# A change to a kernel

A Trainium2 kernel in raw Bass. Each change is traced through the code before it is run; then its result is given, and at the end why.

## The inputs

From the reference program:

~~~python
D_MODEL = 2048
BATCH = 1
SEQ = 256
DEPTH = 2
EPS = 1e-6
LRU_HEADS = 12
LRU_HEAD_DIM = 128
LRU_WIDTH = LRU_HEADS * LRU_HEAD_DIM
CONV_WIDTH = 4
LRU_C = 8.0
DIL_PATTERNS = ((128, 1), (512, 4), (2048, 16))
N_DIL = 3
ATT_HEADS_PER_GROUP = 4
ATT_HEAD_DIM = 128
ATT_HEADS = N_DIL * ATT_HEADS_PER_GROUP
ATT_WIDTH = ATT_HEADS * ATT_HEAD_DIM
ATT_OUT = ATT_HEADS_PER_GROUP * ATT_HEAD_DIM
EVEN_SIZES = (LRU_WIDTH, LRU_WIDTH, ATT_WIDTH, ATT_WIDTH, ATT_WIDTH, ATT_OUT)
EVEN_IN = 2 * LRU_WIDTH + 3 * ATT_WIDTH + ATT_OUT
EVEN_OUT = LRU_WIDTH + ATT_OUT
GLA_HEADS = 4
GLA_DK = 128
GLA_DV = 256
GLA_KW = GLA_HEADS * GLA_DK
GLA_VW = GLA_HEADS * GLA_DV
GLA_RANK = 16
GLA_TAU = 16.0
GLA_CHUNK = 64
SG_GROUPS = 4
SG_GROUP_DIM = 256
SG_WIDTH = SG_GROUPS * SG_GROUP_DIM
SG_CHUNK = 128
ODD_SIZES = (GLA_KW, GLA_KW, GLA_VW, GLA_RANK, GLA_VW, SG_WIDTH, SG_WIDTH, SG_WIDTH)
ODD_IN = 2 * GLA_KW + 2 * GLA_VW + GLA_RANK + 3 * SG_WIDTH
ODD_OUT = GLA_VW + SG_WIDTH
def setup_inputs(seed=0):
    out = dict(first_inputs(seed))
    for name, value in second_inputs(seed + 1).items():
        if name != "x":
            out[name + "_2"] = value
    return out
def setup_inputs(seed=0):
    import zlib
    import numpy as np
    out = dict(_drawn_inputs(seed))
    spreads = {}
    factors = {'hgrn_norm_g_2': 8.0, 'gdn_norm_g_2': 8.0, 'nsa_cmp_pos_2': 6.089}
    for name, (base, spread) in spreads.items():
        noise = np.random.default_rng([zlib.crc32(name.encode()), seed]).standard_normal(out[name].shape)
        drawn = base * np.exp(spread * noise) if base else spread * noise
        out[name] = __import__('jax').numpy.asarray(drawn.astype(out[name].dtype))
    for name, factor in factors.items():
        out[name] = (out[name] * factor).astype(out[name].dtype)
    return out
~~~

## The kernel

This version passes the check below. Parts that the changes do not touch are left out, as marked.

~~~python
from contextlib import ExitStack
import numpy as np
import concourse.bass as bass
from concourse import mybir
F32 = mybir.dt.float32
F32R = mybir.dt.float32r
I32 = mybir.dt.int32
ALU = mybir.AluOpType
ACT = mybir.ActivationFunctionType
AX = mybir.AxisListType
MUL, ADD, SUB, MAX, MIN = ALU.mult, ALU.add, ALU.subtract, ALU.max, ALU.min
D = 2048
EPS = 1e-6
SQ = 128.0 ** -0.5
NRAW = 3
NSPLIT = 5
R1 = ((1, 2), (1, 1), (1, 1))
R4 = ((7, 5), (3, 2))
R3 = ((5, 3), (7, 4), (3, 2), (1, 1), (3, 2), (2, 3))
TILE = 2048
HALF = 1024
# ... lines 22 to 27 stand in the diff
C_EPS = C_LEV + 7 * 128
C_HALF = C_EPS + 1
C_N = C_HALF + 8
COLS = [("ev_conv_w", 48), ("ev_conv_b", 12), ("ev_b_a", 12), ("ev_b_i", 12), ("ev_lam", 12),
        ("od_norm", 16), ("od_b_alpha", 4), ("od_b_s", 4), ("norm00", 16), ("norm02", 16), ("norm10", 16),
        ("norm12", 16), ("gdn_conv", 96), ("lb", 8), ("a_log", 8), ("dt_bias", 8), ("pos0", 32), ("pos1", 32),
        ("final_norm", 16)]
# ... lines 35 to 42 left out
M_G = [0, 384, 768]
M_C = 1152
M_CMP = 1536
M_VAL = M_CMP + 32
M_N = M_VAL + 32
SLOPE = [[2.0 ** (-8.0 * (g + 3 * j + 1) / 12) for j in range(4)] for g in range(3)]
SLOPE2 = [2.0 ** (-8.0 * (h + 1) / 16) for h in range(16)]
# ... lines 50 to 56 stand in the diff
    parts.append(np.full((128, 1), EPS))
    parts.append(np.full((128, 8), -0.5))
# ... lines 59 to 65 stand in the diff
            ok = (d >= 0) & (d <= most) & (d % dil == 0)
            out.append(np.where(ok, d, big))
    for keep in (False, True):
        for base in (0, 128):
            d = base + np.arange(128)[:, None] - (16 * np.arange(15)[None, :] + 31)
            v = (d >= 0) if keep else np.where(d >= 0, d, big)
            out += [v, np.zeros((128, 1))]
    return np.concatenate([np.asarray(x, np.float32) for x in out], axis=1)
def bc(ap, shape):
    return ap.to_broadcast(shape)
def inst(ap, i):
    return ap[:, i * 128:(i + 1) * 128]
def halves(ap):
    return ap.rearrange("p (c n) -> p c n", c=2)
def by_tile(ap):
# ... lines 81 to 130 left out
class Blank:
    def op(self, *args, **kw):
        return self
    activation = tensor_tensor = tensor_scalar = scalar_tensor_tensor = tensor_copy = reciprocal = op
# ... lines 135 to 138 left out
class Memory:
    def __init__(self, nc, ctx, a):
        self.nc, self.ctx, self.a = nc, ctx, a
        sb = self.sb
        self.raw = [sb(f"raw{i}", [128, TILE])[:, :] for i in range(NRAW)]
# ... lines 144 to 148 left out
        self.cst = sb("cst", [128, whole(C_N)])
# ... lines 150 to 154 left out
        self.ident = self.cst[:, C_ID:C_ID + 128]
        self.tri = self.cst[:, C_TRI:C_TRI + 128]
        self.gain = self.cst[:, C_GAIN:C_GAIN + 16]
        self.one = self.cst[:, C_ONE:C_ONE + 128]
# ... lines 159 to 162 left out
        for i, (name, ti, off, w, total) in enumerate(self.pieces):
            n += off == 0
            self.tile_of.append(n - 1)
            if off + w == total:
                self.last_piece.append(i)
# ... lines 168 to 175 left out
    def lev(self, level):
        return self.cst[:, C_LEV + level * 128:C_LEV + (level + 1) * 128]
    def cell(self, n, *key):
        if key not in self.cells:
            self.cells[key] = self.st_n
            self.st_n += n
            assert self.st_n <= 768
        at = self.cells[key]
        return self.st[:, at:at + n]
# ... lines 185 to 261 left out
    def layer4(self, own):
        sb = lambda n, s: self.sb("l4" + n, s, F32, own)
        self.l4_q = sb("q", [128, 16, 256])
# ... lines 265 to 269 left out
        self.l4_dm = sb("dm", [128, 512])[:, 0:448]
# ... lines 271 to 275 left out
        big = sb("big", [128, 8320])
# ... lines 277 to 294 left out
    def wait_ge(self, *event):
        if event not in self.k.value:
            assert not self.k.counted, event
            return
        name, n = self.k.value[event]
        if self.seen.get(name, 0) < n:
            self.seen[name] = n
            self.e.wait_ge(self.k.sem(name), n)
    def up(self, name, *key, frees=()):
        self.last = self.k.add(name, 1, key)
        for b in frees:
            self.k.value["free", b.i, b.n] = self.last
        return self.k.sem(self.last[0]), 1
# ... lines 308 to 372 left out
class Sync(Lane):
    def tiles(self, t0, t1):
        m = self.m
        for i, (name, ti, off, w, total) in enumerate(m.pieces):
# ... lines 377 to 382 left out
            self.e.dma_start(m.raw[t % NRAW][:, 0:total], src).then_inc(*self.landed(f"raw{t % NRAW}", t))
    def program(self):
# ... lines 385 to 387 left out
        def part(n, c0, c1):
            parts = [("x_pair", i) for i in range(c0 // 256, c1 // 256)]
            parts += [("x_in", nb, tt) for nb in range(c0 // 512, c1 // 512) for tt in range(2)]
            e.dma_start(m.x[:, :, c0:c1], xv[:, :, c0:c1]).then_inc(*self.landed(f"x_in{n}", also=parts))
        e.dma_start(m.cst[:, 0:C_TRI], m.a["cst"][:, 0:C_TRI]).then_inc(*self.landed("ident_in"))
        part(0, 0, 256)
        def quarter(i, sem):
            cut = slice(i * 512, i * 512 + 512)
            e.dma_start(m.raw[0][:, cut], m.a[name][ti][:, cut]).then_inc(*sem)
        def half(i, sem):
            cut = slice(i * HALF, i * HALF + HALF)
            e.dma_start(m.raw[1][:, cut], m.a[name][1][:, cut]).then_inc(*sem)
# ... lines 400 to 410 left out
        e.dma_start(m.cst[:, C_TRI:C_N], m.a["cst"][:, C_TRI:C_N]).then_inc(*self.landed("const_in"))
# ... lines 412 to 418 left out
class Pool(Lane):
    def rsqrt(self, n, *key):
        m = self.m
        self.wait_ge("var", *key)
        self.e.tensor_tensor(m.cell(n, "rs", *key), m.cell(n, "var", *key), m.cst[:, C_HALF:C_HALF + n],
                             ALU.pow).then_inc(*self.up("rstd", *key))
# ... lines 425 to 457 left out
        for nb in nbs:
# ... lines 459 to 463 left out
    def inverse_masks(self, H):
        m = self.m
        for level in range(1, 7):
# ... lines 467 to 470 left out
            self.e.tensor_tensor(heads(m.l3_dt[:, 0:512]), heads(m.l3_mx[:, 512:1024]),
                                 bc(m.lev(level).unsqueeze(1), [128, 4, 128]), MUL).then_inc(*self.up("gd_mask", H, level))
# ... lines 473 to 517 left out
class Scalar(Lane):
    def split(self, i):
# ... lines 520 to 524 left out
        else:
            self.wait_ge(f"raw{t % NRAW}", t)
# ... lines 527 to 529 left out
        self.e.activation(m.hi[i % NSPLIT][:, 0:w], m.raw[t % NRAW][:, off:off + w], ACT.Copy).then_inc(*self.up("hi", i))
    def split_half(self, i, half):
# ... lines 532 to 534 left out
        self.e.activation(m.hi[i][:, at], m.raw[0][:, of], ACT.Copy).then_inc(
            *(self.up("hi", i) if half else self.up("hi_half", i)))
    def square(self, norm, tt, nb, src, *event):
# ... lines 538 to 544 left out
        self.e.activation(m.sq[:, :], src, ACT.Square, accum_out=acc).then_inc(*self.up("square", norm, tt, nb))
        self.sq_written = ("square", norm, tt, nb)
    def x_hi(self, norm, i, gain):
# ... lines 548 to 550 left out
        for j in range(2):
            c = 2 * i + j
            self.e.activation(m.xhi[:, c, :], b.t[:, j * 256:(j + 1) * 256], ACT.Copy, scale=gain(c)).then_inc(
# ... lines 554 to 558 left out
        gain = lambda c: self.m.gain[:, c:c + 1]
# ... lines 560 to 562 left out
        for nb in range(4):
# ... lines 564 to 568 left out
        gain = lambda c: self.m.c("od_norm", c)
# ... lines 570 to 580 left out
        gain = lambda c: self.m.cell(16, "gain_x2")[:, c:c + 1]
# ... lines 582 to 598 left out
        gain = lambda c: self.m.c(name, c)
# ... lines 600 to 604 left out
        for nb in range(4):
# ... lines 606 to 609 left out
    def x_hi2(self, norm, i, tt, name):
# ... lines 611 to 613 left out
        for j in range(2):
            c = 2 * i + j
            self.e.activation(m.xhi[:, c, tt * 128:(tt + 1) * 128], b.t[:, j * 128:(j + 1) * 128], ACT.Copy,
                              scale=m.c(name, c)).then_inc(*self.up("xhi", norm, c, tt))
    def boundary(self, tag, part, nbs, src, root, norm=None, name=None):
# ... lines 619 to 621 left out
        for nb in nbs:
# ... lines 623 to 629 left out
        for nb in nbs:
# ... lines 631 to 650 left out
    def evict(self, out, tag, nb, q, scale=None, func=ACT.Copy):
# ... lines 652 to 658 left out
        for nb in range(2 if held else 4):
# ... lines 660 to 713 left out
    def layer1(self):
        m, e = self.m, self.e
        gain = lambda c: m.gain[:, c:c + 1]
# ... lines 717 to 728 left out
        for nb in range(3):
# ... lines 730 to 736 left out
        e.activation(s1, s1, ACT.Exp, scale=-1.0).then_inc(*self.up("lam_exp"))
        self.wait_ge("lam_exp")
        e.activation(s1, s1, ACT.Ln, bias=1.0).then_inc(*self.up("lam_ln"))
# ... lines 740 to 743 left out
        for nb in range(3):
            self.proj(4)
            for tt in range(2):
                self.wait_ge("l1_gate", 11)
                self.wait_ge("rstd", "x0")
# ... lines 749 to 751 left out
        for nb in range(6):
# ... lines 753 to 762 left out
    def sigmoids(self, n, src, tag):
        m = self.m
        for nb in range(n):
            self.proj(4)
            for q in range(2):
                k = nb * 4 + q * 2
                self.wait_ge("scaled", tag, nb, q)
# ... lines 770 to 773 left out
    def lru(self):
# ... lines 775 to 777 left out
        for now in skew(12, 3):
            for s, ch in now:
                if s == 2:
                    self.wait_ge("l1_gate", ch)
                    b = self.bank("l1_gate", ch)
                    e.activation(R[:, ch, :], b.t[:, 0:256], ACT.Sigmoid, bias=m.c("ev_b_a", ch)).then_inc(
                        *self.up("l1_r", ch))
                    e.activation(I[:, ch, :], b.t[:, 256:512], ACT.Sigmoid, bias=m.c("ev_b_i", ch)).then_inc(
# ... lines 786 to 788 left out
                    e.activation(TH[:, ch, 0:256], R[:, ch, :], ACT.Tanh, scale=c8[:, ch:ch + 1]).then_inc(
# ... lines 790 to 793 left out
        for g in range(3):
# ... lines 795 to 799 left out
            e.activation(m4, th, ACT.Ln, scale=-1.0, bias=1.0).then_inc(*self.up("l1_ln", g, 0))
            for ch in range(4 * g, 4 * g + 4):
                e.activation(R[:, ch, :], R[:, ch, :], ACT.Exp, scale=c8[:, ch:ch + 1]).then_inc(*self.up("l1_a", ch))
# ... lines 803 to 809 left out
            e.activation(th, th, ACT.Exp, scale=0.5).then_inc(*self.up("l1_root", g))
# ... lines 811 to 819 left out
    def attention1(self):
        m, e = self.m, self.e
        for t in range(8 * 2 + 5):
            if t >= 6 and t % 2 == 0 and (t - 6) // 2 < 8:
                it = (t - 6) // 2
                j, qt = it // 2, it % 2
# ... lines 826 to 841 left out
            if t >= 1 and t % 2 == 1 and (t - 1) // 2 < 8:
# ... lines 843 to 845 left out
                self.wait_ge("l1_soft", it, "neg")
                e.activation(s, s, ACT.Exp, bias=m.cell(1, "l1_neg", it), accum_out=m.cell(1, "l1_den", it)).then_inc(
# ... lines 848 to 851 left out
        for nb in range(2):
# ... lines 853 to 873 left out
    def tokens(self, tag, dst, last=False):
        for nb in range(2):
# ... lines 876 to 879 left out
            self.wait_ge("rstd", "x1")
# ... lines 881 to 883 left out
    def gla_attention(self):
# ... lines 885 to 887 left out
        for n in range(3):
            self.wait_ge("gla_diff", n)
            if n == 0:
                e.activation(x1, x0, ACT.Exp, scale=-1.0).then_inc(*self.up("da_exp", "gla", "k"))
            x = x2 if n == 1 else x0
            e.activation(x, x, ACT.Exp).then_inc(*self.up("da_exp", "gla", n))
# ... lines 894 to 906 left out
    def gla(self):
# ... lines 908 to 913 left out
        e.activation(ab, ab, ACT.Exp, scale=-1.0).then_inc(*self.up("gla_exp"))
        self.wait_ge("gla_exp")
        e.activation(ab, ab, ACT.Ln, bias=1.0).then_inc(*self.up("gla_ln"))
# ... lines 917 to 958 left out
    def layer3(self):
# ... lines 960 to 962 left out
        e.activation(e1, e1, ACT.Exp).then_inc(*self.up("lb_exp"))
# ... lines 964 to 1015 left out
    def block_tokens(self, dst, tag, nb, z=None):
# ... lines 1017 to 1025 left out
    def conv(self, H, parts=(0, 1, 2)):
        m, e = self.m, self.e
        for part in parts:
            dst = m.l3_qk[:, 4 * part:4 * part + 4, :] if part < 2 else m.l3_vt
            for c0 in (0, 2):
                for ch in (c0, c0 + 1):
                    self.wait_ge("scaled", "l3_z", 3 * H + part, 1)
# ... lines 1033 to 1036 left out
                    e.activation(dst[:, ch, :], m.l3_z[:, part * 4 + ch, 0:256], ACT.Copy,
                                 scale=m.c("gdn_conv", part * 8 + H * 4 + ch)).then_inc(*self.up("conv0", H, part, ch))
# ... lines 1039 to 1049 left out
    def gdn(self, H):
# ... lines 1051 to 1057 left out
        if H == 0:
# ... lines 1059 to 1065 left out
            e.activation(m.cell(8, "ea"), m.c("a_log", 0, 8), ACT.Exp).then_inc(*self.up("small", 1))
            self.wait_ge("small", 0)
            e.activation(sm[:, :, 8:16], bsv[:, :, 8:16], ACT.Exp, scale=-1.0).then_inc(*self.up("small", 2))
            yield
            self.wait_ge("small_v", "abs")
            e.activation(sm[:, :, 16:24], sm[:, :, 16:24], ACT.Exp, scale=-1.0).then_inc(*self.up("small", 3))
            self.wait_ge("small", 3)
            e.activation(sm[:, :, 16:24], sm[:, :, 16:24], ACT.Ln, bias=1.0).then_inc(*self.up("small", 4))
# ... lines 1074 to 1084 left out
        for now in skew(4, 3):
            for s, g in now:
# ... lines 1087 to 1093 left out
                if s == 2:
                    self.wait_ge("gd_ss", H, g)
                    b = self.bank("gd_ss", H, g)
                    e.activation(dst, b.t, ACT.Ln, bias=m.cst[:, C_EPS:C_EPS + 1]).then_inc(
                        *self.up("gd_ln", H, g, frees=[b]))
                    self.wait_ge("gd_ln", H, g)
                    e.activation(dst, dst, ACT.Exp, scale=-0.5).then_inc(*self.up("gd_root", H, g))
# ... lines 1101 to 1104 left out
        e.activation(DT, DT, ACT.Exp).then_inc(*self.up("gd_decay", H))
# ... lines 1106 to 1143 left out
    def hgrn_gates(self, g):
        f = self.m.l3_f[g]
        self.wait_ge("scaled", "l3_f", g, 1)
# ... lines 1147 to 1163 left out
    def layer4(self):
        m, e = self.m, self.e
        for tag, dst in (("l4_vs", m.l4_vs), ("l4_vw", m.l4_vw)):
            self.proj(4)
            if tag == "l4_vs":
                self.wait_all("f0")
                self.wait_ge("rstd", "x4")
            for tt in range(2):
                self.evict(dst[:, tt, :], tag, 0, tt, m.cell(2, "rs", "x4")[:, tt:tt + 1])
# ... lines 1173 to 1179 left out
        self.wait_ge("scaled", "l4_small", 0, 0)
# ... lines 1181 to 1203 left out
    def place_heads(self, n):
        self.placed += 1
        for k in range(4 * n, 4 * n + 4, 2):
            self.to_lhs("l4", self.m.l4_q[:, k:k + 2, :], k, 2, ("used", self.l4_last + n), ("l4_o", 2 * (k + 1) + 1))
# ... lines 1208 to 1226 left out
    def attention4(self):
        m, e = self.m, self.e
        for t in range(32 * 2 + 5):
            if t >= 6 and t % 2 == 0 and (t - 6) // 2 < 32:
                it = (t - 6) // 2
                h, qt = it // 2, it % 2
                self.wait_ge("l4_pv", it)
                b = self.bank("l4_pv", it)
                e.activation(m.l4_q[:, h, qt * 128:(qt + 1) * 128], b.t[:, 0:128], ACT.Copy).then_inc(
# ... lines 1236 to 1247 left out
                b = self.bank("l4_pT", it, 1)
                e.activation(pt[0:15, 512:640], b.t[0:15, 0:128], ACT.Copy).then_inc(*self.up("l4_moved", it, 1, frees=[b]))
            if t >= 1 and t % 2 == 1 and (t - 1) // 2 < 32:
                it = (t - 1) // 2
                nk = 128 * (it % 2 + 1)
                s = m.l4_s[it % 3]
# ... lines 1254 to 1261 stand in the diff
            yield
    def turned(self, tag, i, nb, half):
        m = self.m
        yield
        for tt in range(2):
            self.wait_ge("f_T", tag, nb, tt)
            if half:
                self.wait_ge("acc", "down" + tag, 0, 3)
# ... lines 1270 to 1273 left out
    def ffn(self, layer):
# ... lines 1275 to 1277 left out
        r = m.cell(2, "rs", norm)
        for half, blocks in enumerate((range(0, 6), range(6, 11))):
            for i, nb in enumerate(blocks):
# ... lines 1281 to 1284 left out
                self.wait_ge("rstd", norm)
                for tt in range(2):
# ... lines 1287 to 1289 left out
                    e.activation(m.f_t[(2 * nb + tt) % 4], b.t, ACT.Silu, scale=r[:, tt:tt + 1]).then_inc(
# ... lines 1291 to 1293 left out
            for nb in range(4):
# ... lines 1295 to 1298 left out
                self.wait_ge("acc", "down" + tag, half, nb)
                for tt in range(2):
                    ms = m.f_m[:, tt, nb * 512:(nb + 1) * 512]
                    b = self.bank("acc", "down" + tag, half, nb, tt)
                    if half == 0:
                        e.activation(ms, b.t, ACT.Copy).then_inc(*self.up("f_m0", tag, nb, tt, frees=[b]))
                    else:
                        self.square("m" + tag, tt, nb, ms, "out", "down" + tag, 1, nb, tt)
        if layer == 0:
            self.boundary("down" + tag, 1, (3,), m.f_m, "m" + tag, "x4", "norm10")
            self.bg(self.entry_post("x4", "f0", "norm10"))
        else:
            self.boundary("down" + tag, 1, (3,), m.f_m, "m" + tag)
# ... lines 1312 to 1321 left out
class Vector(Lane):
    def __init__(self, k, m, e, name):
        super().__init__(k, m, e, name)
        self.due = []
# ... lines 1326 to 1335 left out
    def split(self, i):
# ... lines 1337 to 1340 left out
        self.e.tensor_tensor(m.lo[i % NSPLIT][:, 0:w], m.raw[t % NRAW][:, off:off + w],
                             m.hi[i % NSPLIT][:, 0:w].bitcast(F32), SUB).then_inc(*self.up("lo", i))
    def split_half(self, i, half):
# ... lines 1344 to 1346 left out
        self.e.tensor_tensor(m.lo[i][:, at], m.raw[0][:, of], m.hi[i][:, at].bitcast(F32), SUB).then_inc(
            *(self.up("lo", i) if half else self.up("lo_half", i)))
    def mean_root(self, n, scale, *key):
        m = self.m
        self.wait_ge("sum", *key)
        self.e.tensor_scalar(m.cell(n, "var", *key), m.cell(n, "sum", *key), scale, EPS, MUL, ADD).then_inc(
            *self.up("var", *key))
    def rstd(self, norm):
# ... lines 1355 to 1381 left out
    def entry_first(self):
        gain = lambda c: self.m.gain[:, c:c + 1]
# ... lines 1384 to 1388 left out
        self.rstd("x0")
        yield
        self.wait_ge("ident_in")
        self.diag("x0", self.m.cell(2, "rs", "x0"), "rstd", "x0")
# ... lines 1393 to 1395 left out
    def entry_out(self):
        gain = lambda c: self.m.c("od_norm", c)
# ... lines 1398 to 1406 left out
        self.diag("x1", self.m.cell(2, "rs", "x1"), "rstd", "x1")
# ... lines 1408 to 1410 left out
    def entry_final(self):
        m, e = self.m, self.e
        gx, r, s = m.cell(16, "gain_x2"), m.cell(2, "rs", "fin"), m.cell(2, "scale_x2")
        gain = lambda c: gx[:, c:c + 1]
# ... lines 1415 to 1427 left out
        self.wait_ge("rstd", "fin")
# ... lines 1429 to 1441 left out
        self.rstd("x2")
        yield
        self.wait_ge("rstd", "x2")
        e.tensor_tensor(s, r, m.cell(2, "rs", "x2"), MUL).then_inc(*self.up("scale_x2"))
# ... lines 1446 to 1448 left out
    def entry_post(self, norm, tag, name):
        gain = lambda c: self.m.c(name, c)
# ... lines 1451 to 1456 left out
        self.rstd(norm)
        yield
        if norm == "x4":
            self.diag(norm, self.m.cell(2, "rs", norm), "rstd", norm)
# ... lines 1461 to 1473 left out
    def root(self, norm, tt):
# ... lines 1475 to 1479 left out
    def boundary(self, tag, part, nbs, src, root, gpost, loaded, out, norm=None, name=None):
        self.ahead()
        self.feed()
        for nb in nbs:
            self.add(src, tag, part, nb, 0, "acc0")
        for nb in nbs[:-1]:
            self.gain(src, nb, 0, root, gpost, loaded)
        self.root(root, 0)
        self.gain(src, 3, 0, root, gpost, loaded)
        if norm is None:
            self.post(src, root, out, 0, 0)
            for nb in nbs[:-1]:
                self.add(src, tag, part, nb, 1)
            for nb in range(1, 3):
                self.post(src, root, out, nb, 0)
            self.add(src, tag, part, 3, 1)
            self.post(src, root, out, 3, 0)
            self.root(root, 1)
            self.gain(src, 3, 1, root, gpost, loaded)
            for nb in range(4):
                self.post(src, root, out, nb, 1)
            return
        self.feed()
        self.post(src, root, out, 0, 0)
        for nb in nbs[:-1]:
            self.add(src, tag, part, nb, 1)
        self.post(src, root, out, 1, 0)
# ... lines 1507 to 1510 left out
        self.root(root, 1)
# ... lines 1512 to 1514 left out
        for nb in range(2):
            self.post(src, root, out, nb, 1)
        for i in range(4):
            self.x_lo2(norm, i, 1, name)
        self.post(src, root, out, 2, 0)
        self.post(src, root, out, 2, 1, "gain_pool" if len(nbs) > 1 else "gain")
        self.post(src, root, out, 3, 0)
        self.post(src, root, out, 3, 1, "gain_pool")
        self.used += 4
    def evict(self, out, tag, nb, q, scale=None):
# ... lines 1525 to 1528 left out
        r = bc(m.rb[:, :].unsqueeze(1), [128, 2, 256])
        if scale is None:
            t = self.e.tensor_tensor(o, halves(b.t), r, MUL)
        else:
            t = self.e.scalar_tensor_tensor(out=o, in0=halves(b.t), scalar=scale, in1=r, op0=MUL, op1=MUL)
        t.then_inc(*self.up("scaled", tag, nb, q, frees=[b]))
    def pair_block(self, outs, tag, nb, scale=None, *events):
        for q in range(2):
            self.proj(2)
# ... lines 1538 to 1545 stand in the diff
            self.evict_pair(*self.due.pop(0))
# ... lines 1547 to 1553 stand in the diff
        for f in range(2):
# ... lines 1555 to 1560 stand in the diff
            t = e.tensor_tensor(o, o, r, MUL)
        else:
            t = e.scalar_tensor_tensor(out=o, in0=o, scalar=scale, in1=r, op0=MUL, op1=MUL)
        t.then_inc(*self.up("scaled", tag, nb, q))
    def evict_small(self, out, tag, n):
        self.wait_ge("acc", tag, 0)
        b = self.bank("acc", tag, 0, 0)
        self.e.tensor_tensor(out, b.t[0:n, 0:256], self.m.rb[0:n, :], MUL).then_inc(*self.up("scaled", tag, 0, 0, frees=[b]))
# ... lines 1569 to 1582 left out
    def add(self, dst, tag, part, nb, tt, event="acc"):
# ... lines 1584 to 1588 left out
        for nb in range(2 if held else 4):
# ... lines 1590 to 1600 left out
        self.e.tensor_tensor(dst[:, tt, ns], dst[:, tt, ns], gpost[:, ns], MUL).then_inc(*self.up("gain", norm, nb, tt))
    def post(self, src, norm, tag, nb, tt, gain="gain"):
# ... lines 1603 to 1605 left out
        self.wait_ge("rstd", norm, tt)
        self.wait_ge(gain, norm, nb, tt)
        self.e.scalar_tensor_tensor(out=xs, in0=src[:, tt, ns], scalar=m.cell(1, "rs", norm, tt), in1=xs, op0=MUL,
                                    op1=ADD).then_inc(*self.up("x_post", tag, nb, tt))
    def headnorm(self, tag, o, nh, dv, gb, gate, sq, *events):
# ... lines 1611 to 1619 left out
        for tt in range(2):
            r = m.cell(nh, "rs", tag, tt)
            oo = o[:, tt, :].rearrange("p (h e) -> p h e", h=nh)
            self.wait_ge("rstd", tag, tt)
            e.tensor_tensor(oo, oo, bc(r.unsqueeze(2), [128, nh, dv]), MUL).then_inc(*self.up("hn", tag, tt, 0))
# ... lines 1625 to 1629 left out
            g = gb if gb.shape[1] == n else bc(gb.unsqueeze(1), [128, nh, dv])
# ... lines 1631 to 1636 left out
    def gated_norm(self, tag, o, gb, n, sq):
# ... lines 1638 to 1641 left out
        for tt in range(2):
            g4 = gate[:, tt, :].rearrange("p (h e) -> p h e", h=4)
            e.tensor_tensor(g4, g4, bc(gb.unsqueeze(1), [128, 4, 128]), MUL).then_inc(*self.up("hn", tag, tt))
# ... lines 1645 to 1650 left out
        for tt in range(2):
            r = m.cell(4, "rs", tag, tt)
            self.wait_ge("rstd", tag, tt)
# ... lines 1654 to 1661 left out
    def decayed(self, tag, g):
        m, e = self.m, self.e
        S, T, C, At = m.l3_s, m.l3_t, m.l3_c, m.l3_ha
        ident, strict = (m.cst[:, c:c + 128] for c in (C_ID, C_TRI - 1))
        four = lambda ap: bc(ap.unsqueeze(1), [128, 4, 128])
        D, at = m.l3_d, 0
        for now in skew(9, 3):
            for s, it in now[::-1]:
                if s == 0 and it > 1:
# ... lines 1671 to 1681 left out
                    e.tensor_tensor(a, a, bc(pair[:, i, 1:2], [128, n, w]), MUL)
                    e.tensor_tensor(b, b, bc(pair[:, j, 0:1], [128, n, w]), MUL).then_inc(*self.up("da_up", tag, it))
# ... lines 1684 to 1713 left out
    def layer1(self):
        m, e = self.m, self.e
        gain = lambda c: m.gain[:, c:c + 1]
# ... lines 1717 to 1746 left out
        e.tensor_scalar(s2, lam, -1.0, 0.0, MUL, MAX).then_inc(*self.up("lam", "neg"))
        self.wait_ge("lam", "neg")
# ... lines 1749 to 1756 left out
        for nb in range(3):
            self.proj(4)
        self.finish()
        for tag, dst, scale in (("l1_q", m.l1_r, SQ), ("l1_k", m.l1_i, None)):
# ... lines 1761 to 1778 left out
        for nb in range(n):
# ... lines 1780 to 1785 left out
    def lru(self):
        m, e = self.m, self.e
        R, I, TH, xa, xc, ga = m.l1_r, m.l1_i, m.l1_xa, m.l1_xa, m.l1_xc, m.l1_ga
        for now in skew(12, 3):
            for s, ch in now:
                if s == 0:
                    o = xc[:, ch, :]
                    self.wait_ge("scaled", "l1_xa", ch // 4, ch % 4 // 2)
# ... lines 1794 to 1836 left out
    def attention1(self):
        m, e = self.m, self.e
        for t in range(8 * 2 + 5):
            if t >= 6 and t % 2 == 0 and (t - 6) // 2 < 8:
                it = (t - 6) // 2
                j, qt = it // 2, it % 2
# ... lines 1843 to 1849 left out
            if t >= 1 and t % 2 == 1 and (t - 1) // 2 < 8:
                it = (t - 1) // 2
                j, qt = it // 2, it % 2
                nk = 128 * (qt + 1)
# ... lines 1854 to 1858 left out
                for g in range(3):
                    bk, o = self.bank("l1_scores", it, g // 2), (g % 2) * 256
                    mo = M_G[g] + (128 if qt else 0)
                    e.scalar_tensor_tensor(out=s[:, g * nk:(g + 1) * nk], in0=m.l1_dm[:, mo:mo + nk],
                                           scalar=-SLOPE[g][j], in1=bk.t[:, o:o + nk], op0=MUL, op1=ADD).then_inc(
                        *self.up("l1_soft", it, g, frees=[bk] if g else ()))
                self.wait_ge("l1_soft", it, 2)
                mx, nm = m.cell(1, "l1_mx", it), m.cell(1, "l1_neg", it)
                e.tensor_reduce(mx, s[:, 0:3 * nk], AX.X, MAX).then_inc(*self.up("l1_soft", it, "max"))
                self.wait_ge("l1_soft", it, "max")
                e.tensor_scalar(nm, mx, -1.0, None, MUL).then_inc(*self.up("l1_soft", it, "neg"))
            if t >= 3 and t % 2 == 1 and (t - 3) // 2 < 8:
# ... lines 1871 to 1875 left out
                e.reciprocal(rd, m.cell(1, "l1_den", it)).then_inc(*self.up("l1_p", it, 0))
# ... lines 1877 to 1895 left out
        for nb in range(4):
# ... lines 1897 to 1907 left out
    def gla_attention(self):
# ... lines 1909 to 1923 left out
        self.wait_ge("scaled", "l2_q", 0, 1)
        self.wait_ge("scaled", "l2_k", 0, 1)
# ... lines 1926 to 1961 left out
    def gla(self):
# ... lines 1963 to 1996 left out
        e.tensor_tensor(W4, W4, bc(m.tri.unsqueeze(1), [128, 4, 128]), MUL).then_inc(*self.up("gate_w"))
        for tt in range(2):
# ... lines 1999 to 2006 left out
            e.tensor_tensor(z, z, bc(mu.unsqueeze(2), [128, 4, 256]), SUB).then_inc(*self.up("gate_mu", tt, 2))
            yield
        for tt in range(2):
# ... lines 2010 to 2015 left out
            self.wait_ge("rstd", "gate", tt)
            e.tensor_tensor(z, z, bc(m.cell(4, "rs", "gate", tt).unsqueeze(2), [128, 4, 256]), MUL).then_inc(
# ... lines 2018 to 2046 left out
    def layer3(self):
# ... lines 2048 to 2052 left out
        e.reciprocal(e2, e1).then_inc(*self.up("lb", 1))
# ... lines 2054 to 2123 left out
    def conv(self, H, parts=(0, 1, 2)):
# ... lines 2125 to 2143 left out
    def start_inverse(self, H, tt):
# ... lines 2145 to 2148 left out
        e.tensor_tensor(T, L4[:, :, tt * 2, :], bc(m.lev(0).unsqueeze(1), [128, 4, 128]), MUL).then_inc(
            *self.up("gd_t0", H, tt, 0))
        self.wait_ge("gd_t0", H, tt, 0)
        e.tensor_tensor(T, bc(m.ident.unsqueeze(1), [128, 4, 128]), T, SUB).then_inc(*self.up("gd_t0", H, tt, 1))
    def gdn(self, H):
# ... lines 2154 to 2161 left out
        if H == 0:
# ... lines 2163 to 2167 left out
            e.reciprocal(be, be).then_inc(*self.up("small_v", "beta"))
            e.tensor_tensor(ld, bsv[:, :, 0:8], bc(m.c("dt_bias", 0, 8).unsqueeze(1), [128, 2, 8]), ADD).then_inc(
# ... lines 2170 to 2184 left out
        if H == 0:
# ... lines 2186 to 2188 left out
            e.tensor_tensor(ld, ld, bc(m.cell(8, "ea").unsqueeze(1), [128, 2, 8]), MUL).then_inc(*self.up("small_v", "mul"))
# ... lines 2190 to 2193 left out
        for now in skew(4, 3):
            for s, g in now:
                if s == 2:
                    x2 = qk[:, 2 * g:2 * g + 2, :].rearrange("p c n -> p (c n)")
                    self.wait_ge("gd_root", H, g)
                    e.scalar_tensor_tensor(out=x2, in0=x2, scalar=SQ if g < 2 else 1.0,
# ... lines 2200 to 2202 left out
        for now in skew(4, 3):
            for s, h in now:
                if s == 0:
# ... lines 2206 to 2210 left out
                    e.tensor_copy(lb_.rearrange("p (a n) -> p a n", a=2), bc(sm[:, :, 24 + hd + h:25 + hd + h], [128, 2, 128]))
                    e.tensor_copy(bb_.rearrange("p (a n) -> p a n", a=2),
                                  bc(sm[:, :, 8 + hd + h:9 + hd + h], [128, 2, 128])).then_inc(*self.up("gd_bcast", H, h))
# ... lines 2214 to 2228 left out
        for bi in (0, 2):
            e.tensor_tensor(d4[:, :, bi, :], d4[:, :, bi, :], bc(m.tri.unsqueeze(1), [128, 4, 128]), MUL).then_inc(
# ... lines 2231 to 2283 left out
    def hgrn(self, g):
# ... lines 2285 to 2289 left out
        before = "gd1" if g == 0 else "hg0"
# ... lines 2291 to 2304 left out
        self.wait_ge("scaled", "l3_q", g, 1)
# ... lines 2306 to 2315 left out
    def layer4(self):
        m, e = self.m, self.e
        self.proj(4)
        for i, (tag, dst) in enumerate((("l4_kc", m.l4_kc), ("l4_vc", m.l4_vc), ("l4_ks", m.l4_ks), ("l4_kw", m.l4_kw))):
            for q in range(2):
                self.proj(2)
                if (i, q) == (0, 0):
                    self.entered()
                    self.wait_all("f0")
                self.evict_pair(dst[:, 2 * q:2 * q + 2, :], tag, 0, q)
            if i == 1:
                self.bg(self.compress(), (5, 4))
        self.proj(4)
        self.proj_small()
# ... lines 2330 to 2342 stand in the diff
            self.heads(n)
            if n == 3:
                self.between = None
                self.finish()
            self.out_part("nsa_out", n, [n], dst=m.l4_m, last=n == 3, first=n == 0, norm="m4", gpost=m.l4_gpost,
                          loaded="l_gbc4", held=n == 3)
        self.boundary("nsa_out", 3, (2, 3), m.l4_m, "m4", m.l4_gpost, "l_gbc4", "l4", "x5", "norm12")
        self.bg(self.entry_post("x5", "l4", "norm12"))
        self.ends("l4")
    def place_heads(self, n):
        self.placed += 1
        for k in range(4 * n, 4 * n + 4, 2):
            self.to_lhs("l4", self.m.l4_q[:, k:k + 2, :], k, 2)
    def compress(self):
# ... lines 2357 to 2361 left out
        for which, src, tag in ((0, m.l4_kc, "l4_kc"), (1, m.l4_vc, "l4_vc")):
            pos = m.c(f"pos{which}", 0, 32)
            self.wait_ge("scaled", tag, 0, 1)
            if which:
                self.wait_ge("cmp_o", 0)
            for g in range(4):
                s3 = src[:, g, :].rearrange("p (j l) -> p j l", l=16)
                for half in range(2):
                    e.tensor_tensor(r4[:, g, :, half * 16:half * 16 + 16], s3[:, half:half + 15, :],
                                    bc(pos[:, half * 16:half * 16 + 16].unsqueeze(1), [128, 15, 16]), ADD).then_inc(
                        *self.up("cmp_x", which, g, half))
                yield
# ... lines 2374 to 2379 stand in the diff
        for t in range(32 * 2 + 5):
            if t >= 6 and t % 2 == 0 and (t - 6) // 2 < 32:
                self.f.add(("o", (t - 6) // 2))
            if t >= 1 and t % 2 == 1 and (t - 1) // 2 < 32:
                it = (t - 1) // 2
                h, qt = it // 2, it % 2
                nk = 128 * (qt + 1)
                s = m.l4_s[it % 3]
                b0, b1 = self.bank("l4_scores", it, 0), self.bank("l4_scores", it, 1)
# ... lines 2389 to 2402 stand in the diff
                e.tensor_reduce(mx[:, 0:2], s3, AX.X, MAX).then_inc(*self.up("l4_soft", it, "max"))
# ... lines 2404 to 2410 stand in the diff
                nk = 128 * (qt + 1)
                s = m.l4_s[it % 3]
                rg = m.cell(3, "l4_rg", it)
                g3 = m.l4_gl[:, qt, 3 * h:3 * h + 3]
                v0 = 384 + 32 + qt * 16
                self.wait_ge("l4_exp", it, 2)
                e.reciprocal(rg, m.cell(3, "l4_den", it)).then_inc(*self.up("l4_p", it, 0))
                self.wait_ge("l4_p", it, 0)
                self.wait_ge("l4_gl")
                for i, (ap, gate) in enumerate(((s[:, 0:nk], g3[:, 1:2]), (s[:, nk:2 * nk], g3[:, 2:3]),
# ... lines 2421 to 2423 left out
                e.tensor_tensor(s[:, 512:527], s[:, 512:527], dm[:, v0:v0 + 15], MUL).then_inc(*self.up("l4_p", it, 4))
# ... lines 2425 to 2439 left out
    def ffn(self, layer):
# ... lines 2441 to 2443 left out
        r = m.cell(2, "rs", norm)
        for half, blocks in enumerate((range(0, 6), range(6, 11))):
            for i, nb in enumerate(blocks):
# ... lines 2447 to 2449 left out
                self.wait_ge("rstd", norm)
# ... lines 2451 to 2457 left out
            for nb in range(4):
# ... lines 2459 to 2462 left out
                if half:
                    for tt in range(2):
                        self.add(m.f_m, "down" + tag, 1, nb, tt)
                    for tt in range(2):
                        self.gain(m.f_m, nb, tt, "m" + tag, m.f_g, "l_gbc" + tag)
        if layer == 0:
            self.boundary("down" + tag, 1, (3,), m.f_m, "m" + tag, m.f_g, "l_gbc" + tag, tag, "x4", "norm10")
            self.bg(self.entry_post("x4", "f0", "norm10"))
        else:
            self.boundary("down" + tag, 1, (3,), m.f_m, "m" + tag, m.f_g, "l_gbc" + tag, tag)
# ... lines 2473 to 2480 left out
class Tensor(Lane):
# ... lines 2482 to 2519 left out
    def two_tiles(self, name, tiles, ready, lhs=None, turn=None):
# ... lines 2521 to 2523 left out
        for tt in range(2):
            for n, (tag, ti, k0, starts, ends) in enumerate(tiles):
                for hf in range(2):
# ... lines 2527 to 2529 left out
                    if tt == 0:
                        held.append(self.expect(name, ti, hf * HALF))
# ... lines 2532 to 2750 left out
        for nb in range(4):
# ... lines 2752 to 2813 left out
        for nb in range(3):
            block("l1_xa", nb, nb, "B")
        self.bg(self.lru(), R1[0])
        for nb in range(3):
# ... lines 2818 to 2820 left out
        for nb in range(3):
# ... lines 2822 to 2857 left out
    def attention1(self):
        m = self.m
        for t in range(8 * 2 + 5):
            if t >= 5 and t % 2 == 1 and (t - 5) // 2 < 8:
                it = (t - 5) // 2
                j, qt = it // 2, it % 2
                kt = qt + 1
                bk = self.take("ps", "l1_pv", it)
                self.wait_ge("l1_moved", it, qt)
# ... lines 2867 to 2883 left out
            if t % 2 == 0 and t // 2 < 8:
                it = t // 2
                j, qt = it // 2, it % 2
                nk, off = 128 * (qt + 1), 128 * qt
                b = [self.take("ps", "l1_scores", it, i) for i in range(2)]
                self.wait_ge("scaled", "l1_k", 2, 1)
# ... lines 2890 to 2950 left out
    def gla(self):
        m = self.m
        bks = [self.take("ps", "gla_mm", i) for i in range(2)]
        self.wait_ge("scaled", "l2_al", 0, 0)
# ... lines 2955 to 3034 left out
    def conv(self, H, parts=(0, 1, 2)):
# ... lines 3036 to 3187 left out
    def layer4(self):
        m = self.m
        x = self.normed("x4")
        block = lambda tag, nb, i, mode, head=None: self.block((tag, nb), "nsa_in", i, mode, x, head)
        block("l4_vs", 0, 7, "A", self.head("x4", "f0"))
# ... lines 3193 to 3197 left out
        self.project_small(("l4_small", 0), "nsa_small", 48, "x4")
# ... lines 3199 to 3201 left out
        for i in range(4):
            block("l4_q", i, i, "B")
# ... lines 3204 to 3243 left out
    def attention4(self):
        m = self.m
        for t in range(32 * 2 + 5):
            if t >= 5 and t % 2 == 1 and (t - 5) // 2 < 32:
                it = (t - 5) // 2
                h, qt = it // 2, it % 2
                gs = slice(h // 4 * 128, (h // 4 + 1) * 128)
                kt = qt + 1
# ... lines 3252 to 3270 left out
                self.e.transpose(b1.t[0:15, 0:128], s[:, 512:527], m.ident).then_inc(*self.up("l4_pT", it))
            if t % 2 == 0 and t // 2 < 32:
                it = t // 2
                while ("q", it // 8) not in self.f:
                    yield
                h, qt = it // 2, it % 2
# ... lines 3277 to 3283 stand in the diff
                self.mm(b1.t[:, 0:15], q, m.l4_kcm[:, g * 15:(g + 1) * 15]).then_inc(*self.up("l4_scores", it))
            yield
    def turned(self, tag, nb):
        m = self.m
        yield
        for tt in range(2):
# ... lines 3290 to 3296 left out
    def ffn(self, layer):
# ... lines 3298 to 3301 left out
        for half, blocks in enumerate((range(0, 6), range(6, 11))):
# ... lines 3303 to 3308 left out
            for nb in range(4):
                at = nb * 11 + half * 6
                self.project(("down" + tag, half, nb), f"ffn_down{layer}", range(at, at + len(blocks)), "A", h,
                             (m.f_hh, m.f_hl), tail=2 if (half, nb) == (1, 3) else 0,
                             turn=None if layer else self.end("x4", "f0"))
        if layer == 0:
            self.bg(self.entry_post("x4", "f0"))
# ... lines 3316 to 3323 left out
def schedule():
# ... lines 3325 to 3331 left out
    def small(name, n):
        out.append((name, None, 0, 16 * n, 16 * n))
# ... lines 3334 to 3378 left out
def arrange(i):
    def tiles(w, paired=()):
# ... lines 3381 to 3385 left out
        return np.ascontiguousarray(out)
    def small(w):
        return np.ascontiguousarray(w.reshape(16, 128, -1).transpose(1, 0, 2).reshape(128, -1))
    def cols(v):
        return v.reshape(-1, 128).T
    def rows(v):
        return np.ascontiguousarray(np.broadcast_to(v.reshape(1, -1), (128, v.size)))
    f = {k: np.asarray(v) for k, v in i.items()}
    d = {"x": f["x"], "cst": constants(cols(f["ev_norm"][0])), "dist": distances()}
    dist = d["dist"]
    d["dist4"] = np.ascontiguousarray(dist[:, M_C:M_N])
# ... lines 3397 to 3399 left out
    d["ev_wa"] = np.ascontiguousarray(f["ev_w_a"][0].transpose(1, 0, 2).reshape(128, -1))
    d["ev_wi"] = np.ascontiguousarray(f["ev_w_i"][0].transpose(1, 0, 2).reshape(128, -1))
    od = f["od_w_in"][0]
    d["od_in"] = tiles(np.concatenate([od[:, 0:2048], od[:, 2064:6160]], axis=1), PAIRED["od_in"])
# ... lines 3404 to 3408 left out
    d["w_s"] = np.ascontiguousarray(f["od_w_s"][0].transpose(2, 0, 1).reshape(128, -1))
# ... lines 3410 to 3451 left out
~~~

## The check

Each version is built for the chip and then run in the instruction-level simulator with its race detector on. The run must end, and the outputs must be finite and agree with the reference within bounds. A version can fail by a data race, a semaphore race, a deadlock, NaN or inf, wrong values, a read of memory that it has not written, or a refusal by the build. The simulator fills memory that was never written with NaN and refuses most reads of bytes that still belong to an earlier tile.

## Change 1, to the kernel above

~~~diff
--- before.py
+++ after.py
@@ -22,6 +22,7 @@
 LNEXP = "natural_log_exp_and_others"
 C_ID = 0
 C_GAIN = 128
+C_SLOPE = 144
 C_TRI = 256
 C_ONE = 384
 C_LEV = 512
@@ -50,7 +51,8 @@
 def constants(gain):
     s = np.arange(128)[:, None]
     t = np.arange(128)[None, :]
-    parts = [np.eye(128), gain, np.zeros((128, 112)), s <= t, np.ones((128, 128))]
+    slopes = np.broadcast_to(-np.asarray(SLOPE2) / SQ, (128, 16))
+    parts = [np.eye(128), gain, slopes, np.zeros((128, 96)), s <= t, np.ones((128, 128))]
     for level in range(7):
         h = 1 << level
         parts.append((s // (2 * h) == t // (2 * h)) & (s // h != t // h))
@@ -59,7 +61,7 @@
     return np.concatenate([np.asarray(x, np.float32) for x in parts], axis=1)
 def distances():
     out = []
-    big = 1e32
+    big = 1e27
     for dil, most in ((1, 128), (4, 512), (16, 2048), (1, 512)):
         for base, n in ((0, 128), (128, 256)):
             d = base + np.arange(128)[:, None] - np.arange(n)[None, :]
@@ -1254,8 +1256,8 @@
                 mx, den = m.cell(3, "l4_mx", it), m.cell(3, "l4_den", it)
                 self.wait_ge("l4_soft", it, "neg")
                 for i, ap in enumerate((s[:, 0:nk], s[:, nk:2 * nk], s[:, 512:527])):
-                    e.activation(ap, ap, ACT.Exp, bias=mx[:, i:i + 1], accum_out=den[:, i:i + 1]).then_inc(
-                        *self.up("l4_exp", it, i))
+                    e.activation(ap, ap, ACT.Exp, bias=mx[:, i:i + 1], scale=m.cell(2, "l4_up")[:, it % 2:it % 2 + 1],
+                                 accum_out=den[:, i:i + 1]).then_inc(*self.up("l4_exp", it, i))
             if t % 2 == 0 and t // 2 < 32:
                 while ("q", t // 2 // 8) not in self.f:
                     yield
@@ -1538,8 +1540,8 @@
             for event in events:
                 self.wait_ge(*event)
             self.evict_pair(outs[q], tag, nb, q, scale)
-    def evict_later(self, out, tag, nb, q, scale=None):
-        self.due.append((out, tag, nb, q, scale))
+    def evict_later(self, out, tag, nb, q, scale=None, raw=False):
+        self.due.append((out, tag, nb, q, scale, raw))
     def step(self):
         super().step()
         while self.due:
@@ -1547,7 +1549,7 @@
     def finish(self):
         super().finish()
         self.step()
-    def evict_pair(self, out, tag, nb, q, scale=None):
+    def evict_pair(self, out, tag, nb, q, scale=None, raw=False):
         m, e = self.m, self.e
         o = out if len(out.shape) == 3 else halves(out)
         self.wait_ge("acc", tag, nb, q)
@@ -1555,6 +1557,8 @@
             b = self.bank("acc", tag, nb, q, f)
             e.tensor_reduce(o[:, f, :], b.t.rearrange("p (a n) -> p n a", a=2), AX.X, ADD).then_inc(
                 *self.up("summed", tag, nb, q, f, frees=[b]))
+        if raw:
+            return
         self.wait_ge("summed", tag, nb, q, 1)
         r = bc(m.rb[:, :].unsqueeze(1), [128, 2, 256])
         if scale is None:
@@ -2330,13 +2334,15 @@
         self.wait_ge("spread", "x4")
         self.evict_small(m.sq[0:48, 0:256], "l4_small", 48)
         self.finish()
+        self.score_factors()
         self.bg(self.attention4(), R4[0])
         self.l4_last = self.used + 28
         self.placed, self.between = 0, self.heads_between
         for i in range(4):
             for q in range(2):
                 self.proj(2)
-                (self.evict_later if i else self.evict_pair)(m.l4_q[:, i * 4 + 2 * q:i * 4 + 2 * q + 2, :], "l4_q", i, q, SQ)
+                (self.evict_later if i else self.evict_pair)(m.l4_q[:, i * 4 + 2 * q:i * 4 + 2 * q + 2, :], "l4_q", i, q,
+                                                             raw=True)
             self.f.add(("q", i))
         self.rate = R4[1]
         for n in range(4):
@@ -2374,6 +2380,17 @@
             for q in range(8):
                 yield
             yield
+    def score_factors(self):
+        m, e = self.m, self.e
+        r, root = m.cell(2, "rs", "x4"), m.cell(2, "l4_root")
+        slope = m.cell(32, "l4_slope").rearrange("p (a h) -> p a h", a=2)
+        self.wait_ge("rstd", "x4")
+        e.reciprocal(root, r).then_inc(*self.up("l4_factor", "root"))
+        e.tensor_scalar(m.cell(2, "l4_up"), r, SQ, None, MUL).then_inc(*self.up("l4_factor", "up"))
+        e.tensor_scalar(m.cell(2, "l4_down"), r, -SQ, None, MUL).then_inc(*self.up("l4_factor", "down"))
+        self.wait_ge("l4_factor", "root")
+        e.tensor_tensor(slope, bc(m.cst[:, C_SLOPE:C_SLOPE + 16].unsqueeze(1), [128, 2, 16]),
+                        bc(root.unsqueeze(2), [128, 2, 16]), MUL).then_inc(*self.up("l4_factor", "slope"))
     def attention4(self):
         m, e = self.m, self.e
         dm = m.l4_dm
@@ -2389,14 +2406,16 @@
                 mo = 128 if qt else 0
                 s3 = s[:, 0:2 * nk].rearrange("p (a n) -> p a n", a=2)
                 sc = s[:, 512:527]
+                slope = m.cell(32, "l4_slope")[:, 16 * qt + h:16 * qt + h + 1]
                 self.wait_ge("l4_scores", it)
                 self.wait_ge("l_dm4")
+                self.wait_ge("l4_factor", "slope")
                 if it >= 3:
                     self.wait_ge("l4_pT", it - 3)
-                e.scalar_tensor_tensor(out=s3, in0=bc(dm[:, mo:mo + nk].unsqueeze(1), [128, 2, nk]), scalar=-SLOPE2[h],
+                e.scalar_tensor_tensor(out=s3, in0=bc(dm[:, mo:mo + nk].unsqueeze(1), [128, 2, nk]), scalar=slope,
                                        in1=b0.t.rearrange("p (a n) -> p a n", a=2)[:, :, 0:nk], op0=MUL, op1=ADD).then_inc(
                     *self.up("l4_soft", it, 0, frees=[b0]))
-                e.scalar_tensor_tensor(out=sc, in0=dm[:, 384 + qt * 16:384 + qt * 16 + 15], scalar=-SLOPE2[h],
+                e.scalar_tensor_tensor(out=sc, in0=dm[:, 384 + qt * 16:384 + qt * 16 + 15], scalar=slope,
                                        in1=b1.t[:, 0:15], op0=MUL, op1=ADD).then_inc(*self.up("l4_soft", it, 1, frees=[b1]))
                 mx = m.cell(3, "l4_mx", it)
                 self.wait_ge("l4_soft", it, 0)
@@ -2404,7 +2423,8 @@
                 self.wait_ge("l4_soft", it, 1)
                 e.tensor_reduce(mx[:, 2:3], sc, AX.X, MAX).then_inc(*self.up("l4_soft", it, "maxc"))
                 self.wait_ge("l4_soft", it, "maxc")
-                e.tensor_scalar(mx, mx, -1.0, None, MUL).then_inc(*self.up("l4_soft", it, "neg"))
+                e.tensor_scalar(mx, mx, m.cell(2, "l4_down")[:, qt:qt + 1], None, MUL).then_inc(
+                    *self.up("l4_soft", it, "neg"))
             if t >= 3 and t % 2 == 1 and (t - 3) // 2 < 32:
                 it = (t - 3) // 2
                 h, qt = it // 2, it % 2
@@ -3277,7 +3297,7 @@
                 g, nk = h // 4, 128 * (qt + 1)
                 q = m.l4_q[:, h, qt * 128:(qt + 1) * 128]
                 b0, b1 = (self.take("ps", "l4_scores", it, i) for i in range(2))
-                self.wait_ge("scaled", "l4_q", g, 1)
+                self.wait_ge("summed", "l4_q", g, 1, 1)
                 self.wait_ge("cmp_kc")
                 self.mm(b0.t[:, 0:nk], q, m.l4_ks[:, g, 0:nk])
                 self.mm(b0.t[:, 256:256 + nk], q, m.l4_kw[:, g, 0:nk], start=False)
~~~

### Trace

1. Hunks in order.
- `C_SLOPE = 144` names columns 144–159 of `cst`.
- `constants` splits the 112 zero columns into 16 slopes and 96 zeros.
- `big` falls from 1e32 to 1e27 for every distance table.
- Scalar `attention4`: Exp gains a pointer scale from cell `l4_up`.
- `evict_later` and `evict_pair` gain `raw`, which returns after the sums.
- Vector `layer4`: calls `score_factors()` and evicts `l4_q` raw.
- New `score_factors`: cells `l4_root`, `l4_up`, `l4_down` (2 each) and `l4_slope` (32), event `l4_factor`.
- Vector `attention4`: pointer scalars replace `-SLOPE2[h]` and `-1.0`.
- Tensor `attention4`: waits on `("summed","l4_q",g,1,1)` instead of `scaled`.

2. Constant layout. 128 + 16 + 16 + 96 = 256 = `C_TRI`, so `tri`, `one` and the levels keep their columns. Slopes at 128+16 = 144 match. They travel in `cst[:, 0:C_TRI]`, event `ident_in`; Vector executes `self.wait_ge("ident_in")` in `entry_first`, long before `score_factors`. The new constants are written in time.

3. Algebra. The old score was r·SQ·raw − SLOPE2·d. The new one is raw + (−SLOPE2/SQ)(1/r)·d, multiplied by r·SQ inside Exp. Score partitions are query tokens, since `q` is the first matmul operand, so r is per partition. Index for `it`=0: h=0, qt=0, slope column 0, up column 0. `it`=33: h=16//1 halves to 16? Corrected: `it` runs 0..31, so h=`it`//2 is 0..15. `it`=17: h=8, qt=1, column 24, up column 1. `it`=31: h=15, qt=1, column 31, the last of 32. The bias is max·(−r·SQ). The softmax is unchanged in exact arithmetic.

4. Does the matmul read unfinished queries? Head h uses g=h//4; block i=g writes heads 4i+2q+f. The last of the four reductions is (g, q=1, f=1), and `up("summed", tag, nb, q, f)` with f=1 is the key waited for. The three earlier reductions precede it on Vector, a strict FIFO engine by the Trainium skill's PSUM page, and count toward the same event name. For h=0 this is (0,1,1), for h=15 (3,1,1). The removed scaling no longer writes `l4_q`, so nothing writes after that event until Scalar stores `l4_pv` results, which follow the matmuls. The read is ordered.

5. Call shapes. `due` tuples now have six fields and are unpacked into `evict_pair(out, tag, nb, q, scale, raw)`. Other callers get `raw=False` by default. Bank release sits on the reduction itself, `frees=[b]`, so the early return leaks no bank. No unpacking fault remains.

6. Ordering of factors. `r` is produced by Pool; `self.wait_ge("rstd","x4")` stands first. `reciprocal` writes `root`, and the wait on `root` precedes the slope product. `l4_up` and `l4_down` have no direct wait by readers. Vector waits for `("l4_factor","slope")`, fourth increment, which implies increments two and three. Scalar reads `l4_up` after `("l4_soft", it, "neg")`, itself issued after that wait. The chain covers both. Between the two `tensor_scalar` instructions there is no shared written byte.

7. Operand legality. A `[P,1]` fp32 scalar on Vector and a `[128,1]` scale pointer on ScalarE are supported forms. `scalar_tensor_tensor` still has one PSUM input, `in1`. All operands start at partition 0, so no quadrant mismatch arises. `root.unsqueeze(2)` broadcast to [128,2,16] matches `slope`.

8. Cell space. `assert self.st_n <= 768` gains 38 columns. Printed layer-4 cells take 3·32·3 = 288; many other `cell` calls are left out, so the total cannot be formed. No finding.

9. Does `big` still mask? The smallest layer-1 slope is about 2^-8, giving about 4e24, far beyond fp32 score sizes; exp gives 0. In layer 4, 1e27·SLOPE2·11.3/r stays far below 3e38 unless 1/r nears 1e10. Dense and window rows always contain d=0, so their max is finite and ordinary.

10. Fully masked compressed rows: for qt=0, p<31, every d = p−(16j+31) is negative, so all 15 entries equal slope·1e27 =: X, absorbing raw. The max is X. Bias is round(X·(−r·SQ)); `up` and `down` are exact negatives. Formerly the sum was X−X=0. Now Exp sees X·up + bias. If product and sum round separately, the result is exactly 0, exp is 1, den is 15, and the 0/1 table zeroes the row.

11. With one rounding, the residual is the product's rounding error, up to about 1e27·2^-24 scale, near 1e19: exp gives inf or 0, den inf or 0, and the product with its reciprocal is NaN, which the zero table does not remove. The Trainium skill's ScalarE page states one fused multiply-add with a single rounding, measured on the chip. The check runs in a simulator, whose rounding of this step no printed line shows. This exposure is genuine but undecided.

12. Weighing. Ordering, indices, layout and legality all close. The riskiest new access is Exp on the masked compressed row; it closes through `-SQ` and `SQ` giving exactly opposite products if the simulator rounds the product first. Its failure form would be NaN; the unseen cell total is second. A pass is somewhat likelier, with NaN as the chief alternative.

Verdict before the run: it passes the check (chance of passing: 60 in 100).

### Result

The version produced NaN or inf.

~~~text
NonfiniteError: dt.float32@l4s0_set+512:[[544, 128], [1, 15]]_acted has 255 nonfinite elements, 13.28125%
~~~

## Trying a fix

Step 11 found this fault. The message's `+512` and `[1, 15]` are the compressed slice `s[:, 512:527]` after Exp; 255 of 128·15 elements are 17 whole rows, fewer than the 31 fully masked ones, as a rounding residual whose sign varies by row would give.

~~~diff
--- before.py
+++ after.py
@@ -71,5 +71,5 @@
         for base in (0, 128):
             d = base + np.arange(128)[:, None] - (16 * np.arange(15)[None, :] + 31)
-            v = (d >= 0) if keep else np.where(d >= 0, d, big)
+            v = (d >= 0) if keep else np.where(d >= 0, d, 1e7)
             out += [v, np.zeros((128, 1))]
     return np.concatenate([np.asarray(x, np.float32) for x in out], axis=1)
~~~

Masked compressed logits become at most 0.71·1e7 in size, so the rounded bias differs from the exact product by at most 0.25. Exp and den stay finite and nonzero, and the 0/1 table still clears the row. The smallest slope still masks by about 39000, unless real scores are that large. Dense and window rows contain d=0 and keep 1e27. The risk left is a later ordering or accuracy fault that this stop hid. Chance of passing: 88 in 100.

The patched version passed the check.

The run confirms that the compressed table's 1e27 set off the failure. The patch cures it: the fused step still leaves a residual, now at most about 0.25, which the division by `l4_den` cancels. It gives up margin, since partly masked rows at the smallest slope are masked by about 39000 only. That the 14 masked rows outside the 17 held 0 was not shown, and the patched version was not run on a chip.

## Why change 1 failed

The ScalarE page of the Trainium skill decides the case: the affine step is one fused multiply-add with a single rounding, so a bias that was rounded on its own need not cancel the exact product. Before the change Exp had no scale and the bias was exactly -X, so X - X was 0 at any size of `big` that stays finite in fp32. A chip would be harmed too, by that page's measured rounding.

The trace in hindsight. Step 12 closed the case with "if the simulator rounds the product first", an assumption that no step checked and that runs against the rule step 11 had just cited. Under that rule, exact cancellation needs a product that is itself exact, which a data-dependent `r` does not assure. With 31 masked rows per even `it`, over 16 heads, a positive residual somewhere was close to certain.

Step 10 counted the masked rows correctly but offered the separately rounded case as though it stood on equal footing. Step 9 judged `big` by whether it masks and whether it overflows; the patched version shows that its rounding error is a third limit. Step 3 wrote a garbled index for `it` = 33, a value it then noted does not occur. The cell total of step 8 was not a fault.

To carry over. When a change moves a scale into an activation whose bias is a separately rounded product, test fully masked rows with huge sentinels: under a fused multiply-add the two need not cancel, and the possible residual grows with the sentinel.
